# A change to a kernel

A Trainium2 kernel in Tile for eight cores. Each change is traced through the code before it is run; then its result is given, and at the end why.

## The inputs

From the reference program:

~~~python
D_MODEL = 1024
BATCH = 1
SEQ = 512
DEPTH = 1
HEAD_DIM = 64
A_HEADS = 8
A_KV_HEADS = 2
B_HEADS = 8
B_KV_HEADS = 2
WINDOW = 128
BLOCK = 128
GRID_W = 64
ROPE_THETA = 10000.0
N_EXPERTS = 32
TOP_K = 4
D_FF = 1024
MOE_BLOCK = 128
SWIGLU_LIMIT = 7.0
SWIGLU_ALPHA = 1.702
LN_EPS = 1e-5
RMS_EPS = 1e-6
NEG_INF = -1e30
DN_ALPHA = (2.0 * DEPTH) ** 0.25
DN_BETA = (8.0 * DEPTH) ** -0.25
A_Q = A_HEADS * HEAD_DIM
A_KV = A_KV_HEADS * HEAD_DIM
B_Q = B_HEADS * HEAD_DIM
B_KV = B_KV_HEADS * HEAD_DIM
IN_SPLITS = (A_Q, A_KV, A_KV, B_Q, B_KV, B_KV, D_MODEL, D_MODEL)
IN_WIDTH = sum(IN_SPLITS)
IN_OFFSETS = tuple(int(o) for o in np.cumsum(IN_SPLITS)[:-1])
ALIBI_SLOPES = tuple(2.0 ** (-8.0 * (h + 1) / A_HEADS) for h in range(A_HEADS))
kernel_name = "hybrid_window_grid_attn_moe_deepnorm"
~~~

The reference program's inputs, by name, type and shape, before any split over the cores:

~~~text
x: bfloat16 [1, 512, 1024]
ln0_g: bfloat16 [1024]
ln0_b: bfloat16 [1024]
w_in: bfloat16 [1, 1024, 3584]
a_sink: bfloat16 [1, 8]
b_q_norm: bfloat16 [1, 64]
b_k_norm: bfloat16 [1, 64]
w_branch_a: bfloat16 [1, 512, 1024]
w_branch_b: bfloat16 [1, 512, 1024]
w_out: bfloat16 [1, 1024, 1024]
ln1_g: bfloat16 [1, 1024]
ln1_b: bfloat16 [1, 1024]
w_router: bfloat16 [1, 1024, 32]
b_router: bfloat16 [1, 32]
w_gate: bfloat16 [1, 32, 1024, 1024]
b_gate: bfloat16 [1, 32, 1024]
w_up: bfloat16 [1, 32, 1024, 1024]
b_up: bfloat16 [1, 32, 1024]
w_down: bfloat16 [1, 32, 1024, 1024]
b_down: bfloat16 [1, 32, 1024]
ln2_g: bfloat16 [1, 1024]
ln2_b: bfloat16 [1, 1024]
~~~

## The kernel

This version passes the check below. Parts that the changes do not touch are left out, as marked.

~~~python
import numpy as np
import concourse.bass as bass
from concourse import mybir
F32 = mybir.dt.float32
BF = mybir.dt.bfloat16
ALU = mybir.AluOpType
ACTF = mybir.ActivationFunctionType
AX = mybir.AxisListType
CORES = ("core_a", "core_b", "hbm")
GROUP = [list(range(8))]
ALPHA = 2.0 ** 0.25
NEG = -1e30
CAP = 128
def input_shard_spec():
    e = (None, CORES, None, None)
    b = (None, CORES, None)
    return {"w_gate": e, "w_up": e, "w_down": e, "b_gate": b, "b_up": b}
def _tables():
    tok = np.arange(512)
    row, col = tok // 64, tok % 64
    inv = 10000.0 ** (-np.arange(16, dtype=np.float64) * (2.0 / 32))
    ang_r = (row[:, None] * inv[None, :]).reshape(4, 128, 16).transpose(1, 0, 2).reshape(128, 64)
    ang_c = (col[:, None] * inv[None, :])[:128]
    ang = np.concatenate([ang_r, ang_c], 1)
    f32 = np.concatenate([np.cos(ang), np.sin(ang)], 1).astype(np.float32)
    return f32, (2.0 ** -(np.arange(8) + 1.0)).astype(np.float32).reshape(1, 8)
def build(tc, ins, outs):
# ... lines 28 to 32 left out
    slope_d = nc.inline_tensor(slopet.astype(ml_dtypes.bfloat16), name="tab_slope")
    x = ins["x"][0]
    w_in = ins["w_in"][0].rearrange("(k p) n -> p k n", p=128)
    from contextlib import ExitStack
    es = ExitStack()
    cst = es.enter_context(tc.tile_pool(name="cst", bufs=1))
    wpool = es.enter_context(tc.tile_pool(name="wp", bufs=13))
    es_p = ExitStack()
    ps = [es_p.enter_context(tc.tile_pool(name="psA", bufs=1, space=bass.MemoryType.PSUM))]
    nbufs = {"bank": 5, "sm": 2, "o": 1}
    def bank(shape, dt=F32, name="bank", tag="bank"):
        return ps[0].tile(shape, dt, name=name, tag=tag, bufs=nbufs[tag])
    def small(shape, dt=F32, name="small"):
        return bank(shape, dt, name, "sm")
    def unit(name):
        return [wpool.tile([128, 4, 1024], BF, name=f"{name}{i}", tag="unit") for i in range(2)]
# ... lines 49 to 52 left out
    pa1 = es_1.enter_context(tc.tile_pool(name="pa1", bufs=1))
    pa = es_a.enter_context(tc.tile_pool(name="pa", bufs=1))
    xt = pa1.tile([128, 4, 1024], BF, name="xt")
    wi = pa1.tile([128, 8, 640], BF, name="wi")
    x_nat = x.rearrange("(t p) d -> p t d", p=128)
    def wslice(dst0, off, n):
        nc.sync.dma_start(out=wi[:, :, dst0:dst0 + n], in_=w_in[:, :, bass.ds(off, n)])
    tf = cst.tile([128, f32t.shape[1]], F32, name="tf")
    tb = cst.tile([128, 640], BF, name="tb")
    ident, selr, ones, tri, iota = [tb[:, i * 128:(i + 1) * 128] for i in range(5)]
    nc.gpsimd.memset(ones, 1.0)
    nc.gpsimd.affine_select(out=ident, in_=ones, pattern=[[1, 128]], base=0, channel_multiplier=-1, compare_op=ALU.is_equal, fill=0.0)
    gbr = pa1.tile([16, 128], BF, name="gbr")
    gbr1 = pa1.tile([16, 128], BF, name="gbr1")
    grow = pa1.tile([1, 192], BF, name="grow")
    as_row = lambda v: v.rearrange("(o d) -> o d", o=1)
    vecs = [as_row(ins["ln0_g"]), as_row(ins["ln0_b"]), ins["ln1_g"], ins["ln1_b"], ins["ln2_g"], ins["ln2_b"]]
    nc.gpsimd.dma_start(out=gbr[0:8, :], in_=ins["ln0_g"].rearrange("(k p) -> k p", p=128))
    nc.gpsimd.dma_start(out=gbr[8:16, :], in_=ins["ln0_b"].rearrange("(k p) -> k p", p=128))
    for t in range(4):
        (nc.sync if t % 2 else nc.scalar).dma_start(out=xt[:, t, :], in_=x_nat[:, t, :])
    nc.sync.dma_start(out=grow[:, 128:129], in_=ins["a_sink"][0:1, bass.ds(pid, 1)])
    nc.sync.dma_start(out=grow[:, 129:130], in_=slope_d[0:1, bass.ds(pid, 1)])
    wslice(0, 768 + pid * 64, 64)
    wslice(64, 1280 + kv * 64, 64)
    wslice(128, 640 + kv * 64, 64)
    wslice(192, 1408 + kv * 64, 64)
    wslice(256, pid * 64, 64)
    wslice(320, 512 + kv * 64, 64)
    wslice(384, 1536 + pid * 256, 256)
    nc.gpsimd.dma_start(out=grow[:, 0:64], in_=ins["b_q_norm"][0:1, :])
    nc.gpsimd.dma_start(out=grow[:, 64:128], in_=ins["b_k_norm"][0:1, :])
    nc.sync.dma_start(out=tf[:], in_=f32_d[:, :])
    biasA = cst.tile([128, 384], BF, name="biasA")
    nc.gpsimd.iota(biasA[:], pattern=[[-1, 384]], base=128, channel_multiplier=1, allow_small_or_imprecise_dtypes=True)
    nc.gpsimd.affine_select(out=selr[0:6, :], in_=ones[0:6, :], pattern=[[0, 128]], base=-4, channel_multiplier=1, compare_op=ALU.is_ge, fill=0.0)
    xo = cst.tile([128, 512], BF, name="xo")
    wr = cst.tile([128, 8, 32], BF, name="wr")
    brow = cst.tile([1, 32], BF, name="brow")
    bdn = cst.tile([32, 1024], BF, name="bdn")
    bgr = cst.tile([64, 128], BF, name="bgr")
    brows = cst.tile([128, 1024], BF, name="brows")
    nc.gpsimd.memset(brows[:], 0.0)
    nc.gpsimd.memset(brows[32:33, :], 1.0)
    vrow = cst.tile([8, 512], BF, name="vrow")
    vb = [cst.tile([128, 512], BF, name=nm_) for nm_ in ("g0b", "b0b", "g1b", "b1b", "g2b", "b2b")]
    g0b, b0b, g1b, b1b, g2b, b2b = vb
    smalls = [(gbr1[0:8, :], ins["ln1_g"].rearrange("o (k p) -> (o k) p", p=128)),
              (gbr1[8:16, :], ins["ln1_b"].rearrange("o (k p) -> (o k) p", p=128)),
              (wr[:], ins["w_router"][0].rearrange("(k p) e -> p k e", p=128))]
    for h in range(2):
        smalls.append((xo[h * 64:(h + 1) * 64, :], x[bass.ds(pid * 64, 64), h * 512:(h + 1) * 512]))
    smalls.append((brow[:], ins["b_router"][:, :]))
    smalls.append((g0b[0:64, :], vecs[0][0:1, 0:512].broadcast_to([64, 512])))
    smalls.append((g0b[64:128, :], vecs[0][0:1, 512:1024].broadcast_to([64, 512])))
    smalls.append((b0b[0:64, :], vecs[1][0:1, 0:512].broadcast_to([64, 512])))
    smalls.append((b0b[64:128, :], vecs[1][0:1, 512:1024].broadcast_to([64, 512])))
    for n_ in range(2, 6):
        smalls.append((vrow[2 * n_ - 4:2 * n_ - 2, :], vecs[n_].rearrange("o (h f) -> (o h) f", h=2)))
    for i, nm in enumerate(("b_gate", "b_up")):
        smalls.append((bgr[i * 32:(i + 1) * 32, :], ins[nm][0].rearrange("e (f p) -> (e f) p", p=128)))
    smalls.append((brows[0:4, :], ins["b_up"][0]))
    smalls.append((bdn[:], ins["b_down"][0]))
    chain = []
    def stream(dst, src):
        d = nc.sync.dma_start(out=dst, in_=src)
        n_ = len(chain)
        depth = 8 if n_ < 18 else 4 if n_ < 76 else 6
        if len(chain) >= depth:
            tc.add_manual_dep(d.ins, chain[-depth].ins.name,
                              mybir.DependencyInfo(mybir.DependencyClass.Sync, mybir.DependencyReason.DATA),
                              reason="bounded backlog")
        chain.append(d)
        for _ in range(min(len(smalls), 1 if len(chain) % 5 else 2)):
            dst_, src_ = smalls.pop(0)
            nc.sync.dma_start(out=dst_, in_=src_)
    def stream_mat(dst, m):
        v = m.rearrange("(k p) n -> p k n", p=128)
        for k in range(8):
            stream(dst[k // 4][:, k % 4, :], v[:, k, :])
    wb = unit("wb")
    for h, nm in ((0, "w_branch_a"), (1, "w_branch_b")):
        v = ins[nm][0].rearrange("(s p) n -> p s n", p=64)
        for q in range(4):
            stream(wb[q // 2][h * 64:(h + 1) * 64, 2 * (q % 2):2 * (q % 2) + 2, :], v[:, 2 * q:2 * q + 2, :])
    wo = unit("wo")
    stream_mat(wo, ins["w_out"][0])
    trig = [tf[:, i * 80:(i + 1) * 80] for i in range(2)]
    seltw = cst.tile([128, 256], BF, name="seltw")
    selt = seltw[:].rearrange("p (t m) -> p t m", t=4)
    hmf = cst.tile([128, 2, 64], F32, name="hmf")
    halfm = hmf[:].rearrange("p a b -> p (a b)")
    idf = cst.tile([128, 128], F32, name="idf")
    identf = idf[:]
    mhalf = cst.tile([128, 8], F32, name="mhalf")
    nc.vector.memset(mhalf[:], -0.5)
    def rsqrt(o, v, n):
        nc.gpsimd.tensor_tensor(out=o, in0=v, in1=mhalf[:, 0:n], op=ALU.pow)
    xT = pa.tile([128, 8, 512], BF, name="xT")
    st6 = pa1.tile([128, 4, 2, 6], F32, name="st6")
    mv = pa1.tile([128, 4, 2], F32, name="mv")
    gcf = cst.tile([128, 4, 8], F32, name="gcf")
    gb4 = cst.tile([128, 8, 4], BF, name="gb4")
    nat = pa.tile([128, 4, 6, 64], BF, name="nat")
    kA = pa.tile([128, 512], BF, name="kA")
    nc.gpsimd.memset(nat[:, :, 5, :], 0.0)
    nc.gpsimd.memset(kA[64:128, :], 0.0)
    warm = cst.tile([1, 8], F32, name="warm")
# ... lines 161 to 163 left out
    def warm_pe(n):
        for _ in range(n):
            tc.keep_in_program_order(nc.tensor.matmul(heat0[:], lhsT=ones, rhs=ones.unsqueeze(1).broadcast_to([128, 4, 128]), start=True, stop=True))
    warm_pe(7)
    for t in range(4):
        tp = bank([128, 8, 128], BF, name="tp")
        for k in range(8):
            tc.keep_in_program_order(nc.tensor.transpose(tp[:, k, :], xt[:, t, k * 128:(k + 1) * 128], ident))
        nc.scalar.copy(out=xT[:, :, t * 128:(t + 1) * 128], in_=tp[:])
        for h in range(2):
            nc.vector.bn_stats(out=st6[:, t, h, :], in_=xt[:, t, h * 512:(h + 1) * 512])
    gps = small([128, 4, 8], BF, name="gps")
    gpv = gps[:].rearrange("p a k -> p (a k)")
    nc.tensor.transpose(gpv[:, 0:16], gbr[:], ident[0:16, 0:16])
    nc.vector.tensor_copy(out=gcf[:, 0:2], in_=gps[:, 0:2])
    for a in range(2):
        nc.vector.tensor_copy(out=gb4[:, :, 2 * a:2 * a + 2], in_=gps[:, a, :].unsqueeze(2).broadcast_to([128, 8, 2]))
    nc.tensor.matmul(gqs[:], lhsT=ones[0:1, :], rhs=grow[:, 0:128], start=True, stop=True)
    warm_pe(6)
    gqk = pa1.tile([128, 2, 64], F32, name="gqk")
# ... lines 184 to 186 left out
    rstd = pa.tile([128, 4], F32, name="rstd")
    vep = pa1.tile([128, 4], F32, name="vep")
    sv = pa1.tile([128, 4, 3], F32, name="sv")
    nc.vector.tensor_scalar(out=vep[:], in0=mv[:, :, 1], scalar1=1e-5, scalar2=None, op0=ALU.add)
    nc.vector.tensor_scalar(out=sv[:, :, 0], in0=mv[:, :, 0], scalar1=-1.0, scalar2=None, op0=ALU.mult)
    wp_ = pa.tile([128, 8, 640], BF, name="wpr")
    wl = pa.tile([128, 8, 128], BF, name="wl")
# ... lines 194 to 198 left out
    st6r = pa1.tile([128, 4, 3, 2], BF, name="st6r")
# ... lines 200 to 203 left out
    shi = pa.tile([4, 640], BF, name="shi")
    slo = pa.tile([4, 640], BF, name="slo")
    def fold_act(c0, c1):
        for k in range(8):
            nc.scalar.activation(wp_[:, k, c0:c1], wi[:, k, c0:c1], ACTF.Copy, scale=gcf[:, 0, k:k + 1])
    def colsum(c0, c1):
        sA = small([4, 512], name="sA")
        n = c1 - c0
        for k in range(8):
            nc.tensor.matmul(sA[:, 0:n], lhsT=gb4[:, k, :], rhs=wi[:, k, c0:c1], start=(k == 0), stop=(k == 7))
        nc.scalar.copy(out=shi[:, c0:c1], in_=sA[:, 0:n])
        nc.vector.tensor_sub(out=slo[:, c0:c1], in0=sA[:, 0:n], in1=shi[:, c0:c1])
# ... lines 216 to 218 left out
    for k in range(8):
        for t in range(4):
            nc.tensor.matmul(pns[t // 2][:, t % 2, :], lhsT=xT[:, k, t * 128:(t + 1) * 128], rhs=wp_[:, k, 0:256], start=(k == 0 and t % 2 == 0), stop=False)
    skp = small([128, 2], name="skp")
    nc.tensor.matmul(skp[:], lhsT=ones[0:1, :], rhs=grow[:, 128:130], start=True, stop=True)
    skc = cst.tile([128, 2], F32, name="skc")
    nc.vector.tensor_copy(out=skc[:], in_=skp[:])
    nsk = cst.tile([128, 2], F32, name="nsk")
    nc.vector.tensor_scalar(out=nsk[:], in0=skc[:], scalar1=-1.0, scalar2=None, op0=ALU.mult)
    sink, nsink = skc[:, 0:1], nsk[:, 0:1]
    nc.vector.scalar_tensor_tensor(out=biasA[:], in0=biasA[:], scalar=-1.0, in1=biasA[:], op0=ALU.mult, op1=ALU.min)
    nc.vector.tensor_scalar(out=biasA[:], in0=biasA[:], scalar1=skc[:, 1:2], scalar2=None, op0=ALU.mult)
    rp = small([6, 512], BF, name="rp")
    for t in range(4):
        tc.keep_in_program_order(nc.tensor.transpose(rp[:, t * 128:(t + 1) * 128], st6r[:, t].rearrange("p a b -> p (a b)"), ident))
    rows = pa.tile([6, 512], BF, name="rows")
    nc.scalar.copy(out=rows[:], in_=rp[:])
    for k in range(8):
        for t in range(4):
            nc.tensor.matmul(pns[t // 2][:, t % 2, 0:128], lhsT=xT[:, k, t * 128:(t + 1) * 128], rhs=wl[:, k, :], start=False, stop=False)
    for t in range(4):
        for sx in (shi, slo):
            nc.tensor.matmul(pns[t // 2][:, t % 2, :], lhsT=rows[0:4, t * 128:(t + 1) * 128], rhs=sx[:, 0:256], start=False, stop=(sx is slo and t % 2 == 1))
    cosG = pa.tile([128, 4, 2, 64], F32, name="cosG")
    sinG = pa.tile([128, 4, 2, 64], F32, name="sinG")
    gsw = pa1.tile([128, 2, 64], F32, name="gsw")
# ... lines 245 to 248 left out
    for i in range(2):
        for tg, gsrc, dst in ((trig[0], gqk, cosG), (trig[1], gsw, sinG)):
            for b in range(2):
                if b == 0:
                    tv = tg[:, 0:64].rearrange("p (t j) -> p t j", t=4).unsqueeze(2).broadcast_to([128, 4, 2, 16])
                else:
                    tv = tg[:, 64:80].unsqueeze(1).unsqueeze(1).broadcast_to([128, 4, 2, 16])
                gb_ = gsrc[:, i, b * 32:(b + 1) * 32].rearrange("p (s j) -> p s j", s=2).unsqueeze(1).broadcast_to([128, 4, 2, 16])
                nc.gpsimd.tensor_mul(out=dst[:, :, i, b * 32:(b + 1) * 32].rearrange("p t (s j) -> p t s j", s=2), in0=tv, in1=gb_)
    nc.gpsimd.affine_select(out=biasA[:], in_=biasA[:], pattern=[[1, 384]], base=0, channel_multiplier=-1, compare_op=ALU.is_ge, fill=NEG)
    nc.gpsimd.affine_select(out=biasA[:], in_=biasA[:], pattern=[[-1, 384]], base=256, channel_multiplier=1, compare_op=ALU.is_ge, fill=NEG)
    nc.gpsimd.tensor_tensor(out=hmf[:, 0], in0=ident[:, 0:64], in1=ident[:, 64:128], op=ALU.add)
    nc.gpsimd.tensor_scalar(out=hmf[:, 0], in0=hmf[:, 0], scalar1=1.0 / 1024, scalar2=None, op0=ALU.mult)
    nc.gpsimd.tensor_copy(out=hmf[:, 1], in_=hmf[:, 0])
    nc.gpsimd.tensor_copy(out=identf, in_=ident)
    def spread(i, dst):
        bp = bank([128, 512], name="bp")
        for h in range(2):
            mm = (nc.tensor.matmul(bp[h * 64:(h + 1) * 64, :], lhsT=ident[0:8, 2 * i - 4 + h:2 * i - 3 + h].broadcast_to([8, 64]), rhs=vrow[:], start=True, stop=True))
            if i < 4:
                tc.keep_in_program_order(mm)
        nc.scalar.copy(out=dst[:], in_=bp[:])
    gps1 = small([128, 2, 8], BF, name="gps1")
    nc.tensor.transpose(gps1[:].rearrange("p a k -> p (a k)"), gbr1[:], ident[0:16, 0:16])
    nc.vector.tensor_copy(out=gcf[:, 2:4], in_=gps1[:])
    wrf = cst.tile([128, 8, 2, 32], F32, name="wrf")
    onesf = cst.tile([128, 128], F32, name="onesf")
    nc.gpsimd.memset(onesf[:], 1.0)
    epsr = cst.tile([1, 2, 2], F32, name="epsr")
    nc.gpsimd.memset(epsr[:], 0.0)
    nc.gpsimd.memset(epsr[:, 0, 1:2], 1e-5)
    nc.gpsimd.memset(epsr[:, 1, 1:2], 4e-5)
    for i in range(2):
        nc.gpsimd.tensor_mul(out=wrf[:, :, i, :], in0=wr[:], in1=gcf[:, 2 + i, :].unsqueeze(2).broadcast_to([128, 8, 32]))
    pa2 = es_a.enter_context(tc.tile_pool(name="pa2", bufs=1, reuse_waits="tile"))
    R = pa.tile([128, 512], F32, name="R")
    Rp = small([128, 512], name="Rp")
    nc.tensor.matmul(Rp[:], lhsT=selr[0:6, :], rhs=rows[:], start=True, stop=True)
    colsum(256, 384)
    vt = pa.tile([128, 4, 128], BF, name="vt")
    sq = pa.tile([128, 4, 2, 64], F32, name="sq")
    ms = pa.tile([128, 4, 2], F32, name="ms")
    fs = pa.tile([128, 4, 2], F32, name="fs")
    t1 = pa.tile([128, 4, 128], F32, name="t1")
    t2 = pa.tile([128, 4, 128], F32, name="t2")
    qk = pa.tile([128, 4, 2, 64], F32, name="qk", tag="sq")
    for hh in range(2):
        hs = slice(hh * 2, hh * 2 + 2)
        pq = pns[hh][:, :, 0:128]
        nc.scalar.activation(sq[:, hs].rearrange("p t q d -> p t (q d)"), pq, ACTF.Square)
        nc.vector.tensor_mul(out=t1[:, hs], in0=pq, in1=cosG[:, hs].rearrange("p t q d -> p t (q d)"))
        pqv = pq.rearrange("p t (b s j) -> p t b s j", s=2, j=16)
        sg = sinG[:, hs].rearrange("p t q (b s j) -> p t (q b) s j", s=2, j=16)
        t2v = t2[:, hs].rearrange("p t (b s j) -> p t b s j", s=2, j=16)
        for s in range(2):
            nc.vector.tensor_mul(out=t2v[:, :, :, s, :], in0=pqv[:, :, :, 1 - s, :], in1=sg[:, :, :, s, :])
        if hh == 0:
            nc.scalar.copy(out=R[:], in_=Rp[:])
    rsb = rstd[:].unsqueeze(2).broadcast_to([128, 4, 2])
    nc.vector.reduce_sum(out=ms[:], in_=sq[:], axis=AX.X)
    nc.vector.tensor_mul(out=ms[:], in0=ms[:], in1=rsb)
# ... lines 310 to 315 left out
    qkA = pa.tile([128, 512], BF, name="qkA")
    def colproj(c0):
        pt = bank([128, 512], name="pt")
        for k in range(8):
            nc.tensor.matmul(pt[:], lhsT=wp_[:, k, c0:c0 + 128], rhs=xT[:, k, :], start=(k == 0), stop=False)
        for sx in (shi, slo):
            nc.tensor.matmul(pt[:], lhsT=sx[:, c0:c0 + 128], rhs=rows[0:4, :], start=False, stop=(sx is slo))
        return pt
    pA = colproj(256)
    nc.vector.scalar_tensor_tensor(out=qkA[:], in0=pA[:], scalar=0.125, in1=R[:], op0=ALU.mult, op1=ALU.mult)
    nc.vector.tensor_mul(out=kA[0:64, :], in0=pA[64:128, :], in1=R[64:128, :])
    def stats(nm, me, nq, ei):
        pm = bank([128, 2], name="pm")
        pin = tc.keep_in_program_order if nm == "l1" else lambda i: i
        pin(nc.tensor.matmul(pm[:], lhsT=onesf[0:1, :], rhs=epsr[:, ei, :], start=True, stop=False))
        for q in range(nq):
            pin(nc.tensor.matmul(pm[:], lhsT=halfm, rhs=me[:, q, :], start=False, stop=(q == nq - 1)))
        nmu = cst.tile([128, 1], F32, name=nm + "nmu")
        var = cst.tile([128, 1], F32, name=nm + "var")
        rr = cst.tile([128, 1], F32, name=nm + "rr")
# ... lines 336 to 339 left out
    me0 = cst.tile([128, 1, 2], F32, name="me0")
    xoj = cst.tile([128, 512], BF, name="xoj", tag="sqj2")
    xoq = cst.tile([128, 512], BF, name="xoq", tag="sqj")
# ... lines 343 to 345 left out
    h0a = cst.tile([128, 512], F32, name="h0a", tag="ha")
# ... lines 347 to 354 left out
    def span(kind, t):
        if kind == "B":
            return 0, 4
        return max(t - 1, 0), min(t + 2, 4)
# ... lines 359 to 372 left out
    def attend1(i):
# ... lines 374 to 376 left out
        nm = pa2.tile([128, 1], F32, name="nm", bufs=4)
        mx = pa2.tile([128, 1], F32, name="mx", bufs=4)
# ... lines 379 to 384 left out
        sm = pa2.tile([128, 1], F32, name="sm", bufs=4)
        nc.scalar.activation(pr[:, 0:n], sc[:, 0:n], ACTF.Exp, bias=nm[:, 0:1], accum_out=sm[:, 0:1])
        if kind == "A":
            es_ = pa2.tile([128, 1], F32, name="es_", bufs=2)
            nc.scalar.activation(es_[:], sink, ACTF.Exp, bias=nm[:, 0:1])
        soft[i] = (pr, sm, es_ if kind == "A" else None)
    def attend2(i):
# ... lines 392 to 399 left out
        ri = pa2.tile([128, 1], F32, name="ri", bufs=4)
# ... lines 401 to 409 left out
    scx = pa1.tile([128, 4, 1024], BF, name="scx", tag="xt")
    gat = scx[:, 0, :].rearrange("p (i f) -> p i f", i=2)
    grecv = scx[:, 1, :].rearrange("p (r i f) -> p r i f", r=8, i=2)
    def gate(i):
        pg = colproj(384 + 128 * i)
        gt = pa2.tile([128, 512], F32, name="gt", tag="gt", bufs=2)
        nc.vector.tensor_mul(out=gt[:], in0=pg[:], in1=R[:])
        return gt
# ... lines 418 to 421 left out
    wsc.append(pa1.tile([128, 10, 512], BF, name="wsc", tag="wi"))
    nc.vector.tensor_mul(out=fs[:], in0=fs[:], in1=rsb)
    nc.vector.tensor_scalar(out=fs[:, :, 0], in0=fs[:, :, 0], scalar1=0.125, scalar2=None, op0=ALU.mult)
    nc.vector.tensor_mul(out=qk[:].rearrange("p t q d -> p (t q) d"), in0=t1[:].rearrange("p t (q d) -> p (t q) d", q=2),
                         in1=fs[:].rearrange("p t q -> p (t q)").unsqueeze(2).broadcast_to([128, 8, 64]))
    nc.scalar.copy(out=nat[:, :, 0:2, :], in_=qk[:, :, 0, :].unsqueeze(2).broadcast_to([128, 4, 2, 64]))
    nc.scalar.copy(out=nat[:, :, 2, :], in_=qk[:, :, 1, :])
    nc.vector.tensor_sub(out=nat[:, :, 4, :], in0=qk[:, :, 0, :], in1=nat[:, :, 0, :])
# ... lines 430 to 438 left out
    for i, (c, nm_) in enumerate(((0, "qT"), (2, "kT"), (4, "qlT"))):
        tq = tqA[:, i, :] if i < 2 else tqB[:]
        for t in range(4):
            nc.tensor.transpose(tq[:, t * 128:(t + 1) * 128], nat[:, t, c:c + 2, :].rearrange("p c d -> p (c d)"), ident)
        tl = pa.tile([128, 512], BF, name=nm_)
        (nc.scalar.copy if i != 1 else nc.vector.tensor_copy)(out=tl[:], in_=tq)
        qkT.append(tl)
    qT, kT, qlT = qkT
    gts.append(gate(1))
    attend1(2)
    attend2(1)
# ... lines 450 to 472 left out
    attend2(7)
    orecv = scx[:, 2, 512:1024].rearrange("p (r f) -> p r f", r=8)
    nc.vector.tensor_copy(out=oT[:, 384:512], in_=o_ps[:, 384:512])
    with tc.collective(replica_groups=GROUP, shared_outs=[orecv], sems=1, stream="o") as cc:
        inc = cc.remote_dma_broadcast_einops(orecv, oT, remote_sem=cc.sems[0], rearrange="R p (S f) -> S p R f")
        cc.wait_inc(cc.sems[0], inc, acquire=[orecv])
    qs = [slice(q * 256, q * 256 + 256) for q in range(2)]
    def add_stats(nm, dst, ops, ei):
        me = cst.tile([128, 2, 2], F32, name=nm + "me")
        sqj = cst.tile([128, 512], BF, name=nm + "sq", tag="sqj")
        for q in range(2):
            in0, sc_, in1 = ops(qs[q])
            nc.vector.scalar_tensor_tensor(out=dst[:, qs[q]], in0=in0, scalar=sc_, in1=in1, op0=ALU.mult, op1=ALU.add, accum_out=me[:, q, 0:1])
            nc.scalar.activation(sqj[:, qs[q]], dst[:, qs[q]], ACTF.Square, accum_out=me[:, q, 1:2])
        return me
    nc.gpsimd.tensor_mul(out=h0a[:], in0=h0a[:], in1=g0b[:])
    nc.gpsimd.tensor_add(out=h0a[:], in0=h0a[:], in1=b0b[:])
    heat0 = bank([128, 512], name="heat0")
    for i in range(6):
        tc.keep_in_program_order(nc.tensor.matmul(heat0[:], lhsT=ident, rhs=wb[0][:, 0, 0:512], start=True, stop=True))
    spread(2, g1b)
    spread(3, b1b)
    gvs = grecv.rearrange("p r i f -> p (r i) f")
    mer = scx[:, 3, 0:512].rearrange("p (n f) -> p n f", n=8)
    for a_, w_ in ((0, 4), (4, 2), (6, 2)):
        brA = bank([128, w_, 64], name="brA")
        brB = bank([128, w_, 64], name="brB")
        for n in range(w_):
            ncol = slice((a_ + n) * 128, (a_ + n + 1) * 128)
            for s in range(8):
                tc.keep_in_program_order(nc.tensor.matmul(brA[:, n, :], lhsT=wb[s // 4][0:64, s % 4, ncol], rhs=orecv[0:64, s, :], start=(s == 0), stop=(s == 7)))
                tc.keep_in_program_order(nc.tensor.matmul(brB[:, n, :], lhsT=wb[s // 4][64:128, s % 4, ncol], rhs=orecv[64:128, s, :], start=(s == 0), stop=(s == 7)))
        m1 = pa2.tile([128, w_, 64], F32, name="m1", tag="m1", bufs=2)
        m2_ = pa2.tile([128, w_, 64], F32, name="m2_", tag="m2", bufs=2)
        nc.vector.scalar_tensor_tensor(out=m1[:], in0=gvs[:, a_:a_ + w_, :], scalar=1.0, in1=brA[:], op0=ALU.add, op1=ALU.mult)
        nc.vector.scalar_tensor_tensor(out=m2_[:], in0=gvs[:, 8 + a_:8 + a_ + w_, :], scalar=1.0, in1=brB[:], op0=ALU.add, op1=ALU.mult)
# ... lines 509 to 514 left out
    for k in range(8):
        tc.keep_in_program_order(nc.tensor.matmul(scp[:].rearrange("p i e -> p (i e)"), lhsT=onesf[:, 0:64], rhs=wrf[:, k].rearrange("p i e -> p (i e)"), start=(k == 0), stop=False))
    tc.keep_in_program_order(nc.tensor.matmul(scp[:, 1, :], lhsT=ones[0:1, 0:64], rhs=brow[:], start=False, stop=True))
    rsc = cst.tile([64, 2, 32], F32, name="rsc")
    pre = pa2.tile([128, 512], F32, name="pre")
    me1 = add_stats("l1", pre, lambda c: (h0a[:, c], 2.0 * ALPHA, mix[:, c]), 1)
    ht = [bank([128, 2, 128], name=f"ht{i}") for i in range(2)]
    for j in range(4):
        tc.keep_in_program_order(nc.tensor.transpose(ht[j // 2][:, j % 2, :], pre[:, j * 128:(j + 1) * 128], identf))
    nmu1, rr1 = stats("l1", me1, 2, 1)
    hT = pa2.tile([128, 4, 128], F32, name="hT", tag="gt", bufs=2)
# ... lines 526 to 528 left out
    h1 = cst.tile([128, 512], F32, name="h1")
    h1b = cst.tile([128, 512], BF, name="h1b")
    nc.vector.scalar_tensor_tensor(out=h1[:], in0=pre[:], scalar=nmu1[:, 0:1], in1=g1b[:], op0=ALU.add, op1=ALU.mult)
    lg = bank([64, 32], name="lg")
    for j in range(4):
        for h in range(2):
            tc.keep_in_program_order(nc.tensor.matmul(lg[:], lhsT=hT[:, j, h * 64:(h + 1) * 64], rhs=wrf[:, h * 4 + j, 0, :], start=(h == 0 and j == 0), stop=(h == 1 and j == 3)))
    lgs = cst.tile([64, 32], F32, name="lgs")
    tc.keep_in_program_order(nc.vector.scalar_tensor_tensor(out=lgs[:], in0=rsc[:, 0, :], scalar=nmu1[0:64, 0:1], in1=lg[:], op0=ALU.mult, op1=ALU.add))
    tc.keep_in_program_order(nc.vector.scalar_tensor_tensor(out=lgs[:], in0=lgs[:], scalar=rr1[0:64, 0:1], in1=rsc[:, 1, :], op0=ALU.mult, op1=ALU.add))
    es_p.close()
    ps[0] = es.enter_context(tc.tile_pool(name="psB", bufs=1, space=bass.MemoryType.PSUM))
# ... lines 541 to 543 left out
    pb = es.enter_context(tc.tile_pool(name="pb", bufs=1, reuse_waits="tile"))
    xs = pb.tile([128, 4, 8, 128], BF, name="xs")
    h1all = pb.tile([128, 4, 1024], BF, name="h1all")
    cx = pb.tile([128, 4, 4], F32, name="cx")
    rsr = [pb.tile([128, 4, 512], BF, name=f"rsr{h}") for h in range(2)]
    top = cst.tile([64, 8], F32, name="top")
    tc.keep_in_program_order(nc.vector.max(out=top[:], in_=lgs[:]))
    ntop = cst.tile([64, 1], F32, name="ntop")
    tc.keep_in_program_order(nc.vector.tensor_scalar(out=ntop[:], in0=top[:, 0:1], scalar1=-1.0, scalar2=None, op0=ALU.mult))
    ex = cst.tile([64, 32], F32, name="ex")
    nc.scalar.activation(ex[:], lgs[:], ACTF.Exp, bias=ntop[:, 0:1])
    tc.keep_in_program_order(nc.vector.scalar_tensor_tensor(out=h1b[:], in0=h1[:], scalar=rr1[:, 0:1], in1=b1b[:], op0=ALU.mult, op1=ALU.add))
    exm = cst.tile([64, 32], F32, name="exm")
    esum = cst.tile([64, 1], F32, name="esum")
    nc.vector.scalar_tensor_tensor(out=exm[:], in0=lgs[:], scalar=top[:, 3:4], in1=ex[:], op0=ALU.is_ge, op1=ALU.mult, accum_out=esum[:, 0:1])
    nc.vector.reciprocal(out=esum[:], in_=esum[:])
    comb = cst.tile([64, 32], F32, name="comb")
# ... lines 561 to 564 left out
    for h in range(2):
        hs = slice(h * 512, (h + 1) * 512)
        with tc.collective(replica_groups=GROUP, shared_outs=[h1all[:, :, hs]], sems=1, stream=f"h{h}") as cc:
            inc = cc.remote_dma_broadcast_einops(h1all[:, :, hs], h1b[h * 64:(h + 1) * 64, :], remote_sem=cc.sems[0],
                                                 repeat="R (t p) f -> S (R p) t f", sizes={"p": 16})
            cc.wait_inc(cc.sems[0], inc, acquire=[h1all[:, :, hs]])
    ctp = bank([32, 64], name="ctp")
    nc.tensor.transpose(ctp[:], comb[:], identf[0:64, 0:64])
    ctb = cst.tile([32, 64], BF, name="ctb")
    nc.scalar.copy(out=ctb[:], in_=ctp[:])
    h1a = cst.tile([128, 512], F32, name="h1a", tag="ha")
    tc.keep_in_program_order(nc.vector.scalar_tensor_tensor(out=h1[:], in0=h1[:], scalar=rr1[:, 0:1], in1=b1b[:], op0=ALU.mult, op1=ALU.add))
    nc.scalar.mul(h1a[:], h1[:], ALPHA)
    gu = [[pb.tile([128, 8, 128], BF, name=f"gu{i}{b}") for b in range(2)] for i in range(2)]
    sgs = [pb.tile([128, 8, 128], BF, name=f"sg{b}") for b in range(2)]
    tc.keep_in_program_order(nc.scalar.activation(warm[:], mhalf[0:1, :], ACTF.Sigmoid))
    yTs = [pb.tile([128, 4, 128], BF, name=f"yT{h}") for h in range(2)]
# ... lines 582 to 587 left out
    s16 = pb.tile([128, 16], F32, name="s16")
    tc.keep_in_program_order(nc.vector.reduce_sum(out=s16[:], in_=ident.rearrange("p (b j) -> p j b", j=16), axis=AX.X))
    tc.keep_in_program_order(nc.vector.tensor_copy(out=seltw[:, 0:240].rearrange("p (t m) -> p t m", t=3)[:, :, 0:16], in_=s16[:].unsqueeze(1).broadcast_to([128, 3, 16])))
    tc.keep_in_program_order(nc.vector.tensor_copy(out=seltw[:, 240:256], in_=s16[:]))
    onehot = pb.tile([128, 4, 128], BF, name="onehot")
    tc.keep_in_program_order(nc.gpsimd.tensor_copy(out=onehot[:], in_=ident[:, 0:4].unsqueeze(2).broadcast_to([128, 4, 128])))
# ... lines 594 to 599 left out
    msk = pb.tile([128, 4, 4], BF, name="msk")
# ... lines 601 to 610 left out
    cnt = pb.tile([1, 5], mybir.dt.int32, name="cnt")
    nc.vector.tensor_scalar(out=cnt[:, 0:4], in0=rk[0:1, 16:20], scalar1=1.0, scalar2=float(CAP), op0=ALU.max, op1=ALU.min)
    nc.vector.reduce_max(out=cnt[:, 4:5], in_=rk[0:1, 16:20], axis=AX.X)
    rnk = pb.tile([128, 4, 4], F32, name="rnk")
    bigm = pb.tile([128, 4, 4], F32, name="bigm")
# ... lines 616 to 618 left out
    sel = [pb.tile([128, 4, 128], BF, name=f"sel{t}") for t in range(4)]
# ... lines 620 to 634 left out
    cxh = pb.tile([128, 2, 4, 4], BF, name="cxh")
# ... lines 636 to 638 left out
    def gather(es_):
        for k4, e in [(a, b) for a in range(2) for b in es_]:
            px = bank([128, 4, 128], name="px")
            for k in range(4):
                kk = k4 * 4 + k
                for t in range(4):
                    nc.tensor.matmul(dyn(nc.tensor, e, px[:, k, :]), lhsT=h1all[:, t, kk * 128:(kk + 1) * 128], rhs=dyn(nc.tensor, e, sel[t][:, e, :]), start=(t == 0), stop=(t == 3))
            o_ = xs[:, e, k4 * 4:k4 * 4 + 4, :]
            if k4:
                nc.scalar.activation(dyn(nc.scalar, e, o_), dyn(nc.scalar, e, px[:]), ACTF.Copy)
            else:
                nc.vector.tensor_copy(out=dyn(nc.vector, e, o_), in_=dyn(nc.vector, e, px[:]))
    wsl = pb.tile([128, 4], F32, name="wsl")
    def slot_weights():
        wps = bank([128, 4, 2], name="wps")
        for e in range(4):
            for t in range(4):
                nc.tensor.matmul(wps[:, e, :], lhsT=sel[t][:, e, :], rhs=cxh[:, :, t, e], start=(t == 0), stop=(t == 3))
        nc.vector.reduce_sum(out=wsl[:], in_=wps[:], axis=AX.X)
    selT = pb.tile([128, 4, 4, 128], BF, name="selT")
    bgf = cst.tile([128, 2, 4, 8], F32, name="bgf")
    bgp = bank([128, 64], BF, name="bgp")
    nc.tensor.transpose(bgp[:], bgr[:], ident[0:64, 0:64])
    nc.vector.tensor_copy(out=bgf[:].rearrange("p i e f -> p (i e f)"), in_=bgp[:])
    ys = pb.tile([128, 4, 1024], BF, name="ys")
    part = pb.tile([128, 4, 1024], BF, name="part", tag="xs")
    pacc = pb.tile([128, 4, 1024], BF, name="pacc")
# ... lines 666 to 668 left out
    def load_gu(e):
        wg, wu = unit(f"wg{e}"), unit(f"wu{e}")
        stream_mat(wg, ins["w_gate"][0, e])
        stream_mat(wu, ins["w_up"][0, e])
        return wg, wu
    def load_d(e):
        wd = unit(f"wd{e}")
        v = ins["w_down"][0, e].rearrange("(k p) n -> p k n", p=128)
        if e < 3:
            stream_mat(wd, ins["w_down"][0, e])
            downs[e] = lambda f, h: wd[f // 4][:, f % 4, h * 512:(h + 1) * 512]
        else:
            hv = [w_[:].rearrange("p k n -> p (k n)").rearrange("p (f n) -> p f n", f=8) for w_ in wd]
            for h in range(2):
                for q in range(4):
                    stream(hv[h][:, 2 * q:2 * q + 2, :], v[:, 2 * q:2 * q + 2, h * 512:(h + 1) * 512])
            downs[e] = lambda f, h: hv[h][:, f, :]
    dv1 = lambda e, ap: ap.shape_from_register(shp1[e])
    def proj(e, i, w_, f4):
        pg = bank([128, 4, 128], name="pg")
        for f in range(4):
            ff = f4 * 4 + f
            fs_ = slice(ff * 128, (ff + 1) * 128)
            if i:
                nc.tensor.matmul(dyn(nc.tensor, e, pg[:, f, :]), lhsT=brows[:, fs_], rhs=dyn(nc.tensor, e, onehot[:, e, :]), start=True, stop=False)
            for k in range(8):
                nc.tensor.matmul(dyn(nc.tensor, e, pg[:, f, :]), lhsT=w_[k // 4][:, k % 4, fs_],
                                 rhs=dyn(nc.tensor, e, xs[:, e, k, :]), start=(i == 0 and k == 0), stop=(k == 7))
        return pg
    def gate(e, wg):
        g2, sg = gu[0][e % 2], sgs[e % 2]
        for f4 in range(2):
            fs_ = slice(f4 * 4, f4 * 4 + 4)
            pg = proj(e, 0, wg, f4)
            for f in range(4):
                ff = f4 * 4 + f
                nc.vector.tensor_scalar(out=dv1(e, g2[:, ff, :]), in0=dv1(e, pg[:, f, :]), scalar1=bgf[:, 0, e, ff:ff + 1], scalar2=7.0, op0=ALU.add, op1=ALU.min)
            nc.scalar.activation(dyn(nc.scalar, e, sg[:, fs_]), dyn(nc.scalar, e, g2[:, fs_]), ACTF.Sigmoid, scale=1.702)
        for f4 in range(2):
            fs_ = slice(f4 * 4, f4 * 4 + 4)
            nc.vector.tensor_mul(out=sg[:, fs_], in0=sg[:, fs_], in1=g2[:, fs_])
        acts[e] = sg
    def up(e, wu):
        uc, sg = gu[1][e % 2], acts[e]
        at = pb.tile([128, 8, 128], BF, name="at", bufs=2)
        for f4 in range(2):
            fs_ = slice(f4 * 4, f4 * 4 + 4)
            pg = proj(e, 1, wu, f4)
            nc.vector.tensor_scalar(out=dyn(nc.vector, e, uc[:, fs_]), in0=dyn(nc.vector, e, pg[:]), scalar1=8.0, scalar2=-6.0, op0=ALU.min, op1=ALU.max)
            nc.vector.tensor_mul(out=at[:, fs_], in0=uc[:, fs_], in1=sg[:, fs_])
        acts[e] = at
    def gate_up(e):
        wg, wu = load_gu(e)
        gate(e, wg)
        up(e, wu)
    def down(e, h, py, fs_):
        for f in fs_:
            tc.keep_in_program_order(nc.tensor.matmul(py[:], lhsT=acts[e][:, f, :], rhs=downs[e](f, h), start=(f == 0), stop=(f == 7)))
        if 7 in fs_:
            nc.scalar.activation(ys[:, e, h * 512:(h + 1) * 512], py[:], ACTF.Identity, scale=wsl[:, e:e + 1])
    def down_t(e, h):
        pyT = bank([128, 4, 128], name="pyT")
        for nb in range(4):
            for f in range(8):
                nc.tensor.matmul(dyn(nc.tensor, e, pyT[:, nb, :]), lhsT=downs[e](f, h)[:, nb * 128:(nb + 1) * 128],
                                 rhs=dyn(nc.tensor, e, acts[e][:, f, :]), start=(f == 0), stop=(f == 7))
        if h:
            nc.scalar.activation(dyn(nc.scalar, e, yTs[h][:]), dyn(nc.scalar, e, pyT[:]), ACTF.Copy)
        else:
            nc.vector.tensor_copy(out=dyn(nc.vector, e, yTs[h][:]), in_=dyn(nc.vector, e, pyT[:]))
    def turn(e, h):
        py = bank([128, 4, 128], BF, name="py")
        for nb in range(4):
            nc.tensor.transpose(py[:, nb, :], yTs[h][:, nb, :], ident)
        nc.scalar.activation(ys[:, e, h * 512:(h + 1) * 512], py[:].rearrange("p a b -> p (a b)"), ACTF.Identity, scale=wsl[:, e:e + 1])
    def transp(e):
        pt_ = bank([128, 4, 128], BF, name="pt_")
        for t in range(4):
            nc.tensor.transpose(pt_[:, t, :], sel[t][:, e, :], ident)
        nc.scalar.copy(out=selT[:, e], in_=pt_[:])
    odd = {}
    def combine(es_, h, dst, prev, ts=range(4)):
        hs = slice(h * 512, (h + 1) * 512)
        pos = {t: odd[h, t] if (h, t) in odd else bank([128, 512], name=f"po{t}") for t in ts}
        for e in es_:
            for t in ts:
                keep = t % 2 and prev is None
                mm = nc.tensor.matmul(pos[t][:], lhsT=selT[:, e, t, :], rhs=ys[:, e, hs], start=(e == es_[0] and (h, t) not in odd), stop=(e == es_[-1] and not keep))
                if prev is not None:
                    tc.keep_in_program_order(mm)
        for t in ts:
            po = pos[t]
            if t % 2:
                if prev is None:
                    odd[h, t] = po
                else:
                    nc.scalar.copy(out=dst[:, t, hs], in_=po[:])
            elif prev is None:
                nc.vector.tensor_copy(out=dst[:, t, hs], in_=po[:])
            else:
                nc.vector.tensor_add(out=dst[:, t, hs], in0=po[:], in1=prev[:, t, hs])
    gather((0, 1))
    gate_up(0)
# ... lines 772 to 807 left out
    tmp = pb.tile([128, 8, 128], BF, name="tmp", tag="at", bufs=2)
    rsh = pb.tile([128, 4], F32, name="rsh")
    ycf = pb.tile([128, 1024], F32, name="ycf", tag="fin")
    wsc1 = pb.tile([128, 1], F32, name="wsc1")
    cwe = pb.tile([128, 2, 4], BF, name="cwe")
    bge = pb.tile([128, 2, 8], F32, name="bge")
    with tc.If(top_cnt > CAP):
        with tc.For_i(0, 4, 1) as e:
# ... lines 816 to 818 left out
            nc.vector.tensor_copy(out=cwe[:, 1].unsqueeze(2), in_=cxl[:, :, one])
            nc.vector.tensor_copy(out=bge[:].unsqueeze(2), in_=bgf[:, :, one, :])
            with tc.For_i(0, (top_cnt - 1) // CAP, 1):
                nc.vector.tensor_scalar(out=rsh[:], in0=rsh[:], scalar1=-float(CAP), scalar2=None, op0=ALU.add)
# ... lines 823 to 827 left out
                for t in range(4):
                    nc.tensor.matmul(wp1, lhsT=sc_sel[:, t, :], rhs=cwe[:, 0, t:t + 1], start=(t == 0), stop=False)
                    nc.tensor.matmul(wp1, lhsT=sc_sel[:, t, :], rhs=cwe[:, 1, t:t + 1], start=False, stop=(t == 3))
                nc.vector.tensor_copy(out=wsc1[:], in_=wp1)
                with tc.For_i(0, 8, 1) as k:
                    for t in range(4):
                        nc.tensor.matmul(oc[:, 0:128], lhsT=h1all[:, t, bass.ds(k * 128, 128)], rhs=sc_sel[:, t, :], start=(t == 0), stop=(t == 3))
                    nc.vector.tensor_copy(out=xc[:, bass.ds(k, 1), :], in_=oc[:, 0:128].unsqueeze(1))
                pt_ = bank([128, 4, 128], BF, name="pt_")
                for t in range(4):
                    nc.tensor.transpose(pt_[:, t, :], sc_sel[:, t, :], ident)
                nc.scalar.copy(out=sc_selT, in_=pt_[:])
                nc.vector.memset(ycf[:], 0.0)
                with tc.For_i(0, 8, 1) as f:
                    fs_ = bass.ds(f * 128, 128)
                    nc.gpsimd.dma_start(out=wgb, in_=ins["w_gate"][0, one].rearrange("o (k p) n -> p (o k) n", p=128)[:, :, fs_])
                    nc.gpsimd.dma_start(out=wub, in_=ins["w_up"][0, one].rearrange("o (k p) n -> p (o k) n", p=128)[:, :, fs_])
                    nc.gpsimd.dma_start(out=wdb, in_=ins["w_down"][0, one].rearrange("o p n -> (o p) n")[fs_, :])
                    pg = ob[:, 0:256].rearrange("p (i n) -> p i n", i=2)
                    for i, w_ in enumerate((wgb, wub)):
                        for k in range(8):
                            nc.tensor.matmul(pg[:, i, :], lhsT=w_[:, k, :], rhs=xc[:, k, :], start=(k == 0), stop=(k == 7))
                        nc.vector.tensor_scalar(out=tmp[:, i, :], in0=pg[:, i, :], scalar1=bge[:, i, bass.ds(f, 1)], scalar2=7.0, op0=ALU.add, op1=ALU.min)
                    nc.scalar.activation(tmp[:, 2, :], tmp[:, 0, :], ACTF.Sigmoid, scale=1.702)
                    nc.vector.tensor_scalar(out=tmp[:, 1, :], in0=tmp[:, 1, :], scalar1=-7.0, scalar2=1.0, op0=ALU.max, op1=ALU.add)
                    nc.vector.tensor_mul(out=tmp[:, 2, :], in0=tmp[:, 2, :], in1=tmp[:, 0, :])
                    nc.vector.tensor_mul(out=tmp[:, 3, :], in0=tmp[:, 1, :], in1=tmp[:, 2, :])
                    for h in range(2):
                        hs = slice(h * 512, (h + 1) * 512)
                        nc.tensor.matmul(oc[:], lhsT=tmp[:, 3, :], rhs=wdb[:, hs], start=True, stop=True)
                        nc.vector.tensor_add(out=ycf[:, hs], in0=oc[:], in1=ycf[:, hs])
                nc.scalar.activation(yc, ycf[:], ACTF.Identity, scale=wsc1[:, 0:1])
                with tc.For_i(0, 4, 1) as t:
                    for h in range(2):
                        hs = slice(h * 512, (h + 1) * 512)
                        nc.tensor.matmul(oc[:], lhsT=sc_selT[:, bass.ds(t, 1), :].rearrange("p o m -> p (o m)"), rhs=yc[:, hs], start=True, stop=True)
                        pv = pacc[:, bass.ds(t, 1), hs].rearrange("p o m -> p (o m)")
                        nc.vector.tensor_add(out=pv, in0=oc[:], in1=pv)
        for h in range(2):
            for t in (1, 3):
                nc.tensor.matmul(odd[h, t][:], lhsT=ident, rhs=pacc[:, t, h * 512:(h + 1) * 512], start=False, stop=False)
    py3.append(bank([128, 512], name="py31"))
    def reduce_scatter(h, t0, t1):
        dst = rsr[h][:, t0:t1, :]
        with tc.collective(replica_groups=GROUP, shared_outs=[dst], sems=1, stream=f"r{h}{t0}") as cc:
            inc = cc.remote_dma_broadcast_einops(dst, part[:, t0:t1, h * 512:(h + 1) * 512], remote_sem=cc.sems[0],
                                                 rearrange="R (S p) t f -> S (R p) t f", sizes={"p": 16})
            cc.wait_inc(cc.sems[0], inc, acquire=[dst])
    down(3, 1, py3[1], range(4))
    for h in range(2):
        for t in (0, 2):
            combine((3,), h, part, pacc, range(t, t + 2))
            reduce_scatter(h, t, t + 2)
            if h == 0 and t == 0:
                down(3, 1, py3[1], range(4, 8))
    acc = [bank([128, 256], name=f"acc{q}") for q in range(2)]
    for h in range(2):
        hs = slice(h * 64, (h + 1) * 64)
        for q in range(2):
            nc.tensor.matmul(acc[q][hs, :], lhsT=ctb[:], rhs=bdn[:, h * 512 + q * 256:h * 512 + (q + 1) * 256], start=True, stop=False)
        for t0 in (0, 2):
            for q in range(2):
                for t in (t0, t0 + 1):
                    nc.tensor.matmul(acc[q][hs, :], lhsT=selt[:, t, :], rhs=rsr[h][:, t, q * 256:(q + 1) * 256], start=False, stop=(t == 3))
    fin = pb.tile([128, 1024], F32, name="fin", tag="fin")[:, 0:512]
    me2 = add_stats("l2", fin, lambda c: (acc[c.start // 256][:], 1.0, h1a[:, c]), 0)
    nmu2, rr2 = stats("l2", me2, 2, 0)
    fo = pb.tile([128, 512], BF, name="fo")
    nc.vector.scalar_tensor_tensor(out=fin[:], in0=fin[:], scalar=nmu2[:, 0:1], in1=g2b[:], op0=ALU.add, op1=ALU.mult)
    for q in range(2):
        nc.vector.scalar_tensor_tensor(out=fo[:, qs[q]], in0=fin[:, qs[q]], scalar=rr2[:, 0:1], in1=b2b[:, qs[q]], op0=ALU.mult, op1=ALU.add)
    ev = pb.tile([128, 8, 512], BF, name="ev", tag="h1all")
    ov = out[0].rearrange("(r p) d -> p r d", p=64)
    for q in range(2):
        cs = slice(q * 256, (q + 1) * 256)
        with tc.collective(replica_groups=GROUP, shared_outs=[ev[:, :, cs]], sems=1, stream=f"f{q}") as cc:
            inc = cc.remote_dma_broadcast_einops(ev[:, :, cs], fo[:, cs], remote_sem=cc.sems[0], repeat="R p f -> S p R f")
# ... lines 905 to 908 left out
    es.close()
def kernel(tc, ins, outs):
    build(tc, ins, outs)
~~~

## The check

Each version is built for the chip and then run in the instruction-level simulator with its race detector on. The run must end, and the outputs must be finite and agree with the reference within bounds. A version can fail by a data race, a semaphore race, a deadlock, NaN or inf, wrong values, a read of memory that it has not written, or a refusal by the build. The simulator fills memory that was never written with NaN and refuses most reads of bytes that still belong to an earlier tile. Tile gives a tile its slot at its first write; tiles of one tag take their slots in the order in which the code first writes them, while other ready work may be reordered; a deadlock over slots is found when the kernel is built. The race detector takes semaphore waits and drains, with what follows from them, as order. Queue order serves between TensorE's matmuls and transposes, except in the row-tile case below; on another engine it does not order a compute instruction's write after an earlier compute instruction's read, whatever the distance. It also counts as data races, when nothing orders them, two engines on one PSUM bank and 32-partition quadrant, reads included; two matmuls from different row tiles of one tiling mode into one bank and quadrant; and two Pool instructions in which different Q7 cores both read or both write the same 16 partitions, the cores being counted from each operand's start partition. A wait on an engine's compute instruction covers its earlier compute instructions. Most reads of SBUF or PSUM bytes last written under another tensor's name are refused, padding included.

## Change 1, to the kernel above

~~~diff
--- before.py
+++ after.py
@@ -89,12 +89,12 @@
     xo = cst.tile([128, 512], BF, name="xo")
     wr = cst.tile([128, 8, 32], BF, name="wr")
     brow = cst.tile([1, 32], BF, name="brow")
-    bdn = cst.tile([32, 1024], BF, name="bdn")
+    bdn = cst.tile([64, 1024], BF, name="bdn")
     bgr = cst.tile([64, 128], BF, name="bgr")
     brows = cst.tile([128, 1024], BF, name="brows")
     nc.gpsimd.memset(brows[:], 0.0)
     nc.gpsimd.memset(brows[32:33, :], 1.0)
-    vrow = cst.tile([8, 512], BF, name="vrow")
+    vrow = cst.tile([64, 512], BF, name="vrow")
     vb = [cst.tile([128, 512], BF, name=nm_) for nm_ in ("g0b", "b0b", "g1b", "b1b", "g2b", "b2b")]
     g0b, b0b, g1b, b1b, g2b, b2b = vb
     smalls = [(gbr1[0:8, :], ins["ln1_g"].rearrange("o (k p) -> (o k) p", p=128)),
@@ -103,16 +103,12 @@
     for h in range(2):
         smalls.append((xo[h * 64:(h + 1) * 64, :], x[bass.ds(pid * 64, 64), h * 512:(h + 1) * 512]))
     smalls.append((brow[:], ins["b_router"][:, :]))
-    smalls.append((g0b[0:64, :], vecs[0][0:1, 0:512].broadcast_to([64, 512])))
-    smalls.append((g0b[64:128, :], vecs[0][0:1, 512:1024].broadcast_to([64, 512])))
-    smalls.append((b0b[0:64, :], vecs[1][0:1, 0:512].broadcast_to([64, 512])))
-    smalls.append((b0b[64:128, :], vecs[1][0:1, 512:1024].broadcast_to([64, 512])))
-    for n_ in range(2, 6):
-        smalls.append((vrow[2 * n_ - 4:2 * n_ - 2, :], vecs[n_].rearrange("o (h f) -> (o h) f", h=2)))
+    for n_ in range(6):
+        smalls.append((vrow[32 + 2 * n_:34 + 2 * n_, :], vecs[n_].rearrange("o (h f) -> (o h) f", h=2)))
     for i, nm in enumerate(("b_gate", "b_up")):
         smalls.append((bgr[i * 32:(i + 1) * 32, :], ins[nm][0].rearrange("e (f p) -> (e f) p", p=128)))
     smalls.append((brows[0:4, :], ins["b_up"][0]))
-    smalls.append((bdn[:], ins["b_down"][0]))
+    smalls.append((bdn[0:32, :], ins["b_down"][0]))
     chain = []
     def stream(dst, src):
         d = nc.sync.dma_start(out=dst, in_=src)
@@ -261,12 +257,13 @@
     nc.gpsimd.tensor_scalar(out=hmf[:, 0], in0=hmf[:, 0], scalar1=1.0 / 1024, scalar2=None, op0=ALU.mult)
     nc.gpsimd.tensor_copy(out=hmf[:, 1], in_=hmf[:, 0])
     nc.gpsimd.tensor_copy(out=identf, in_=ident)
+    selv = bdn[32:44, 0:768]
+    nc.gpsimd.tensor_copy(out=selv.rearrange("p (c m) -> p c m", m=64), in_=ident[32:44, 32:44].unsqueeze(2).broadcast_to([12, 12, 64]))
     def spread(i, dst):
         bp = bank([128, 512], name="bp")
-        for h in range(2):
-            mm = (nc.tensor.matmul(bp[h * 64:(h + 1) * 64, :], lhsT=ident[0:8, 2 * i - 4 + h:2 * i - 3 + h].broadcast_to([8, 64]), rhs=vrow[:], start=True, stop=True))
-            if i < 4:
-                tc.keep_in_program_order(mm)
+        mm = nc.tensor.matmul(bp[:], lhsT=selv[:, i * 128:(i + 1) * 128], rhs=vrow[32:44, :], start=True, stop=True)
+        if i < 4:
+            tc.keep_in_program_order(mm)
         nc.scalar.copy(out=dst[:], in_=bp[:])
     gps1 = small([128, 2, 8], BF, name="gps1")
     nc.tensor.transpose(gps1[:].rearrange("p a k -> p (a k)"), gbr1[:], ident[0:16, 0:16])
@@ -490,6 +487,8 @@
     heat0 = bank([128, 512], name="heat0")
     for i in range(6):
         tc.keep_in_program_order(nc.tensor.matmul(heat0[:], lhsT=ident, rhs=wb[0][:, 0, 0:512], start=True, stop=True))
+    spread(0, g0b)
+    spread(1, b0b)
     spread(2, g1b)
     spread(3, b1b)
     gvs = grecv.rearrange("p r i f -> p (r i) f")
@@ -714,6 +713,14 @@
         for f4 in range(2):
             fs_ = slice(f4 * 4, f4 * 4 + 4)
             pg = proj(e, 1, wu, f4)
+            if e == 3 and f4 == 1:
+                for f2 in range(2):
+                    f2_ = slice(4 + f2 * 2, 6 + f2 * 2)
+                    for f in range(2):
+                        ff = 4 + f2 * 2 + f
+                        nc.vector.tensor_scalar(out=dv1(e, uc[:, ff, :]), in0=dv1(e, pg[:, f2 * 2 + f, :]), scalar1=8.0, scalar2=-6.0, op0=ALU.min, op1=ALU.max)
+                    nc.vector.tensor_mul(out=at[:, f2_], in0=uc[:, f2_], in1=sg[:, f2_])
+                continue
             nc.vector.tensor_scalar(out=dyn(nc.vector, e, uc[:, fs_]), in0=dyn(nc.vector, e, pg[:]), scalar1=8.0, scalar2=-6.0, op0=ALU.min, op1=ALU.max)
             nc.vector.tensor_mul(out=at[:, fs_], in0=uc[:, fs_], in1=sg[:, fs_])
         acts[e] = at
@@ -884,7 +891,7 @@
     for h in range(2):
         hs = slice(h * 64, (h + 1) * 64)
         for q in range(2):
-            nc.tensor.matmul(acc[q][hs, :], lhsT=ctb[:], rhs=bdn[:, h * 512 + q * 256:h * 512 + (q + 1) * 256], start=True, stop=False)
+            nc.tensor.matmul(acc[q][hs, :], lhsT=ctb[:], rhs=bdn[0:32, h * 512 + q * 256:h * 512 + (q + 1) * 256], start=True, stop=False)
         for t0 in (0, 2):
             for q in range(2):
                 for t in (t0, t0 + 1):
~~~

### Trace

1. The diff, in order.
 - `bdn` goes from [32,1024] to [64,1024] and `vrow` from [8,512] to [64,512], both in `cst` with the same bytes per partition.
 - The four broadcast DMAs into `g0b` and `b0b` go. Six DMAs fill `vrow[32:44]`, and the `b_down` DMA now targets `bdn[0:32, :]`.
 - New `selv = bdn[32:44, 0:768]`, filled by a Pool copy from `ident[32:44, 32:44]`. `spread` becomes one matmul with K=12, M=128, N=512.
 - `spread(0, g0b)` and `spread(1, b0b)` are added after the `heat0` matmuls, with two more `bp` tiles of tag "bank".
 - `up` gets a split path for e=3, f4=1, writing `uc`/`at` in two-block pieces through `dv1`.
 - The `acc` matmul reads `bdn[0:32, ...]`.

2. Tile sizes. A [64,1024] BF tile takes 2048 bytes per partition and [32,1024] takes the same; `vrow` stays at 1024. The space total does not grow.

3. Rows of `vrow`. For `n_`=0 the DMA writes rows 32:34, for `n_`=2 rows 36:38, for `n_`=5 rows 42:44. Each source `vecs[n_].rearrange("o (h f) -> (o h) f", h=2)` is [2,512]. `vecs[0]` and `vecs[1]` come from `as_row`, so they are [1,1024] like the others. Rows 32 to 43 are all filled, and `spread` reads exactly `vrow[32:44, :]`. Rows 0:32 and 44:64 are never read in the printed lines.

4. How many entries does `smalls` now hold, and are all of them issued? Formerly 3+2+1+4+4+2+1+1=18; now 3+2+1+6+2+1+1=16. `stream` pops one or two per call. `wb` alone makes 8 calls and `wo` 8 more, which gives 16 pops from the single ones plus extra trips at lengths 5, 10 and 15. All are drained.

5. Contents of `selv`. `ident[32+a, 32+b]` is 1 where a=b. Broadcast over m=64, `selv[a, c*64+m]` is 1 where a=c. For i=0, columns 0:128 give c=0 for outputs 0..63 and c=1 for 64..127, which pick `vrow` rows 32 and 33, the two halves of `ln0_g`. For i=3, c=6 and 7 pick rows 38 and 39; for i=5, c=10 and 11 pick rows 42 and 43. The values match the layout in which partitions 64..127 hold columns 512..1023.

6. Legality of the matmul. `lhsT` and `rhs` both start at partition 32 with 12 rows, output is 512 fp32 columns, one 2 KiB bank. The Trainium skill page on TensorE allows row starts of 0/32/64/96 when the tile position matches the operands. Legal.

7. Does the new row tile at 32 collide in a bank with another row tile? A `bp` bank is released only after `nc.scalar.copy(out=dst[:], in_=bp[:])`, which itself waits on the `bp` matmul. A later tile in that slot, such as `brB` or `pm`, is therefore ordered after it through ScalarE. `heat0` has no reader, but it is a full 128-row matmul and not another row tile of the same mode. This question closes.

8. The Pool copy. It writes `bdn[32:44]`, while the DMA writes `bdn[0:32]`: disjoint partitions. Its input `ident` was written by a Pool `affine_select` starting at partition 0, while this operand starts at 32, so the cores differ by the start-partition count. That is a read after write, for which Tile tracks the dependency and supplies the wait. The neighbouring `nc.gpsimd.tensor_copy(out=identf, in_=ident)` also reads those partitions, starting from 0; both only read `ident` and neither writes bytes of the other. Whether the detector counts such a pair of reads on its own is not settled by the printed lines; it stays as a minor possibility.

9. The removed DMAs and their readers. Who writes `g0b` and `b0b` now? Before, `smalls` held `(g0b[0:64, :], ...)`, `(g0b[64:128, :], ...)` and the `b0b` pair, issued with the `wb`/`wo` streams near the top. After the change the only printed writers are `spread(0, g0b)` and `spread(1, b0b)`, through `nc.scalar.copy(out=dst[:], in_=bp[:])`.
 The readers stand here, unchanged:
 `nc.gpsimd.tensor_mul(out=h0a[:], in0=h0a[:], in1=g0b[:])`
 `nc.gpsimd.tensor_add(out=h0a[:], in0=h0a[:], in1=b0b[:])`
 followed by `heat0 = bank(...)`, the six warm matmuls, and only then the added `spread(0, g0b)` and `spread(1, b0b)`.

10. Could Tile move the write ahead of the read? Dependencies are taken from the access history in code order. At the `tensor_mul`, `g0b` has no earlier write, so there is no read-after-write edge. The later ScalarE copy is recorded as a write after that read, so the edge goes from the read to the write: the copy must follow the multiply. Reordering of ready work cannot invert this.

11. What does the read meet? `g0b` takes its slot at its first write, and none has occurred. Its 1024 bytes per partition hold nothing written under that name. The simulator either refuses the access or delivers the NaN fill. `h0a` then feeds `add_stats("l1", pre, lambda c: (h0a[:, c], ...))`, and everything downstream. Lines 343-345 and 347-354 are left out; the change does not touch them, and the earlier version had no need to write these tiles there.

12. The `up` split. For e=3, f4=1: f2=0 gives `ff`=4,5 from `pg` blocks 0,1; f2=1 gives `ff`=6,7 from blocks 2,3. The multiplies cover `at[:, 4:6]` and `at[:, 6:8]`, so 4:8 is complete. `continue` is the last trip and `acts[e] = at` still runs. `dv1` is applied to [128,128] slices as in `gate`. Full-width multiplies read `uc` columns beyond the count, as the f4=0 path also does over the same buffer used earlier by e=1.

13. The `acc` matmul: `ctb` has 32 partitions and `bdn[0:32, ...]` has 32. Shapes agree, and the `selv` rows are not read.

14. Weighing. The use of `g0b` and `b0b` before their only write holds on every schedule, and comes ahead of the possible Pool read-pair concern in certainty. The forecast is a read of never-written memory; a build-time refusal or slot cycle over the unallocated tile is the second possibility, and NaN downstream a third.

Verdict before the run: it reads memory that it has not written, or goes out of bounds (chance of passing: 4 in 100).

### Result

The version read memory that it had not written, or went out of bounds.

~~~text
concourse.bass_interp.WorkerFailure: Worker process crashed during simulation: 1 (exit code 1), 2 (exit code 1), 3 (exit code 1), 4 (exit code 1), 5 (exit code 1), 6 (exit code 1), 7 (exit code 1), 8 (exit code 1)
Worker 1 raised RuntimeError: Attempt to read data for sbuf tensor g0b_150 (id: 21) accessed memory that's uninitialized
(The other workers' errors are in this exception's `raised`, and on stderr.)
~~~

## Trying a fix

Step 9 found this: `g0b_150` is read by the `h0a` multiply above its only writer, `spread(0, g0b)`; `b0b` has the same slip. Both readers must follow both spreads. Step 8's Pool read pair on `ident` partitions 32 to 43 goes too, by moving the `selv` copy to VectorE.

~~~diff
--- before.py
+++ after.py
@@ -259,5 +259,5 @@
     nc.gpsimd.tensor_copy(out=identf, in_=ident)
     selv = bdn[32:44, 0:768]
-    nc.gpsimd.tensor_copy(out=selv.rearrange("p (c m) -> p c m", m=64), in_=ident[32:44, 32:44].unsqueeze(2).broadcast_to([12, 12, 64]))
+    nc.vector.tensor_copy(out=selv.rearrange("p (c m) -> p c m", m=64), in_=ident[32:44, 32:44].unsqueeze(2).broadcast_to([12, 12, 64]))
     def spread(i, dst):
         bp = bank([128, 512], name="bp")
@@ -483,6 +483,4 @@
             nc.scalar.activation(sqj[:, qs[q]], dst[:, qs[q]], ACTF.Square, accum_out=me[:, q, 1:2])
         return me
-    nc.gpsimd.tensor_mul(out=h0a[:], in0=h0a[:], in1=g0b[:])
-    nc.gpsimd.tensor_add(out=h0a[:], in0=h0a[:], in1=b0b[:])
     heat0 = bank([128, 512], name="heat0")
     for i in range(6):
@@ -490,4 +488,6 @@
     spread(0, g0b)
     spread(1, b0b)
+    nc.gpsimd.tensor_mul(out=h0a[:], in0=h0a[:], in1=g0b[:])
+    nc.gpsimd.tensor_add(out=h0a[:], in0=h0a[:], in1=b0b[:])
     spread(2, g1b)
     spread(3, b1b)
~~~

The ScalarE copies now precede the two Pool readers in code order, so Tile makes the readers wait, and `add_stats("l1", ...)` still comes later. The order of bank tiles and matmuls is unchanged, and no space is added. The VectorE copy touches one quadrant and bytes apart from the `b_down` rows. What remains is a fault that the first crash hid, perhaps in the split of `up` or the two added banks. Chance of passing: 82 in 100.

The patched version passed the check.

The run confirms that the fault is cured: the multiply and the add now wait for real fills, though the patched version was not run on a chip. The try's "Both readers must follow both spreads" asks more than is needed: the multiply has to follow only `spread(0, g0b)`, and the add only `spread(1, b0b)`. Moving both `spread` calls above them would also serve, at another place in the matmul order. The try also removes step 8's read pair, but no run reported it or tested the `selv` move alone, so that move is a precaution.

## Why change 1 failed

Tile derives dependencies from the order in which the code makes accesses. The ScalarE copy in `spread`, coming later in the code, was a write that had to wait for the read, so the read came first on every schedule. With the multiply and the add below both calls, they are reads after writes, which Tile makes wait. Before the change, the four broadcast DMAs in `smalls` protected them. The message names `g0b_150`, the tile that the multiply reads; that `b0b` had the same slip follows from the code.

On a chip, the multiply would use whatever SBUF held, so harm follows from the code, though that is not run.

The trace in hindsight. Steps 9 to 11 decided it.

Step 8 is false in "Whether the detector counts such a pair of reads on its own is not settled by the printed lines": the check's text says that two Pool instructions in which different Q7 cores both read the same 16 partitions count. Counted from the start partition, `ident[32:44, ...]` is core 0's, and partitions 32 to 47 of the full `ident` copy are core 2's. No printed line shows whether something else orders the two. The patched version does not have this pair, because `selv` is filled on VectorE, and the failing run reported none.

Step 1 is inexact on `up`: `dv1` wraps only the one-block writes of `uc` and their reads of `pg`, while the two-block multiplies into `at` go without it. The result does not turn on this.

The result ends the doubts in steps 11 and 14: the build succeeded and the simulator refused the read. Step 11 leaned on left-out lines for earlier writers, and the message bears it out.

To carry over. When a tile's loads are replaced by a computed fill placed later in the code, find each reader of that tile and check that the fill precedes it in code order, since Tile turns a later write into one that waits for the read.
